# A change to a kernel

A Trainium2 kernel in raw Bass. Each change is traced through the code before it is run; then its result is given, and at the end why.

## The inputs

From the reference program:

~~~python
D_MODEL = 1024
BATCH = 1
SEQ = 512
DEPTH = 2
RET_HEADS = 4
RET_DK = 128
RET_DV = 128
FOX_HEADS = 8
FOX_DH = 64
D_FF = 2816
CHUNK = 128
Q_BLOCK = 128
ROPE_BASE = 10000.0
EPS = 1e-6
RET_QK = RET_HEADS * RET_DK
RET_V = RET_HEADS * RET_DV
FOX_W = FOX_HEADS * FOX_DH
IN_SPLITS = (RET_QK, RET_QK, RET_V, RET_V, FOX_W, FOX_W, FOX_W, FOX_HEADS, D_MODEL, D_MODEL)
IN_COLS = sum(IN_SPLITS)
BLOCK = 128
NORM_EPS = 1e-6
SWA_WINDOW = 128
SWA_HEADS = 4
SWA_KV_HEADS = 2
SWA_HEAD_DIM = 64
CONV_WIDTH = 256
CONV_K = 3
MLA_HEADS = 4
MLA_Q_RANK = 256
MLA_KV_RANK = 128
MLA_NOPE_DIM = 64
MLA_ROPE_DIM = 32
MLA_V_DIM = 64
ROPE_THETA = 10000.0
SB_HEADS = 4
SB_HEAD_DIM = 64
GROUP_WIDTH = 256
N_GROUPS = 4
D_MIX = GROUP_WIDTH * N_GROUPS
A_Q = SWA_HEADS * SWA_HEAD_DIM
A_KV = SWA_KV_HEADS * SWA_HEAD_DIM
SB_W = SB_HEADS * SB_HEAD_DIM
D_IN = int(sum(IN_SIZES))
SPLIT_IDX = [int(v) for v in np.cumsum(IN_SIZES)[:-1]]
_drawn_inputs = setup_inputs
def setup_inputs(seed=0):
    out = dict(first_inputs(seed))
    for name, value in second_inputs(seed + 1).items():
        if name != "x":
            out[name + "_2"] = value
    return out
def setup_inputs(seed=0):
    import zlib
    import numpy as np
    out = dict(_drawn_inputs(seed))
    spreads = {}
    factors = {'ret_norm': 3.362,
     'norm_ffn2': 2.733,
     'attn_sinks_2': 8.0,
     'conv_b_2': 8.0,
     'mla_q_norm_2': 5.922,
     'mla_kv_norm_2': 3.596}
    for name, (base, spread) in spreads.items():
        noise = np.random.default_rng([zlib.crc32(name.encode()), seed]).standard_normal(out[name].shape)
        drawn = base * np.exp(spread * noise) if base else spread * noise
        out[name] = __import__('jax').numpy.asarray(drawn.astype(out[name].dtype))
    for name, factor in factors.items():
        out[name] = (out[name] * factor).astype(out[name].dtype)
    return out
~~~

## The kernel

This version passes the check below. Parts that the changes do not touch are left out, as marked.

~~~python
from contextlib import ExitStack
import numpy as np
import concourse.bass as bass
import concourse.mybir as mybir
F32 = mybir.dt.float32
F32R = mybir.dt.float32r
I32 = mybir.dt.int32
BF16 = mybir.dt.bfloat16
ALU = mybir.AluOpType
ACT = mybir.ActivationFunctionType
AX_X = mybir.AxisListType.X
P = 128
D, S, DEPTH, F = 1024, 512, 2, 2816
KD = D // P
TT = S // P
KF = F // P
RH, RDK = 4, 128
# ... lines 18 to 22 left out
MH, M_NOPE, M_ROPE, M_V, QR, KVR = 4, 64, 32, 64, 256, 128
# ... lines 24 to 30 left out
TM_COLS = KR_AT + KR_W
EPS = 1e-6
NEG = -1e31
UNITS = 8
# ... lines 35 to 41 stand in the diff
PLAINS = (6, 4, 4, 4)
SEVENS = tuple(KF - n for n in PLAINS)
PLAIN_AT = tuple(sum(PLAINS[:f]) for f in range(2 * DEPTH))
SEVEN_AT = tuple(sum(SEVENS[:f]) for f in range(2 * DEPTH))
# ... lines 46 to 67 left out
BT_CONV = BT_DK + 2
BT_GATE = BT_CONV + 6
BT_WOUT = BT_GATE + KD
LAYER2 = BT_WOUT + KD
SECOND = DEPTH * LAYER1
# ... lines 73 to 89 left out
class At:
    def __init__(self, four, more):
        self.four, self.more = four, more
    def __add__(self, panels):
        return At(self.four, self.more + panels)
    def fours(self, count):
        return At(self.four + count, self.more)
    @property
    def slot(self):
        return self.more % SLOTS
    def done(self, panels=1):
        return self.four * SLOTS + (self.more + panels)
    @property
    def raw(self):
        return self.more % RAW_SLOTS
    def landed(self):
        return (self.four * (SLOTS // RAW_SLOTS) + (self.more // RAW_SLOTS + 1)) * 16
class Steps:
    def __init__(self, sem, *names, started=0):
        self.sem, self.names, self.n, self.started = sem, names, len(names), started
    def at(self, round_, name):
        return self.sem, round_ * self.n + (self.names.index(name) + 1 + self.started)
    def before(self, round_):
        return self.sem, round_ * self.n + self.started
def build(nc, stream, x_in, vec, const, mask, decay, rope, ff_w, pos, rows, out):
    ctx = ExitStack()
    with ctx:
# ... lines 117 to 120 left out
        def sem(name):
            return ctx.enter_context(nc.semaphore(name))
        psum = ctx.enter_context(nc.psum_tensor("bank", [P, 8 * S], F32))
        bank = [psum[:, i * S:(i + 1) * S] for i in range(8)]
# ... lines 125 to 136 left out
        rstd = sb("rstd", [P, S])
        stds = sb("stds", [P, 2 * TT])
        std_col, std2 = stds[:, 0:TT], stds[:, TT:2 * TT]
        cols = sb("cols", [P, 2 * TT])
        rstd_col, r1_col = cols[:, 0:TT], cols[:, TT:2 * TT]
        raw = sb("raw", [P, RAW_SLOTS, PANEL])
        gap("wl", 192)
        wl = sb("wl", [P, SLOTS, PANEL], F32R)
        wh = sb("wh", [P, SLOTS, PANEL], F32R)
# ... lines 146 to 331 left out
        g_post = sb("g_post", [P, D], F32, out_mem)
        g_next = sb("g_next", [P, D], F32, out_mem)
        hn = sb("hn", [P, 2, D], F32, out_mem)
# ... lines 335 to 338 left out
        zrest, zstd, zinv, xsum, xstd, xinv = (sb(name, [P, TT], F32, out_mem)
                                               for name in ("zrest", "zstd", "zinv", "xsum", "xstd", "xinv"))
        gap("ygh", 352, out_mem)
        ygh = sb("ygh", [P, KD, S], F32R, out_mem)
        ygl = sb("ygl", [P, KD, S], F32R, out_mem)
        out_mem.close()
        hyb.close()
# ... lines 346 to 363 stand in the diff
        fin_sq = Steps(sem("final_squares_act"), "SQ")
        fin_acc = Steps(sem("final_squares_dve"), "ACC")
        fin_sd = Steps(sem("final_act"), "S2")
        fin_r = Steps(sem("final_dve"), "R1", "A", "B", "R2")
        fin_x = Steps(sem("final_x_dve"), "X")
        chain_col_pe = Steps(sem("chain_col_pe"), "COL")
        chain_bc_pe = Steps(sem("chain_bc_pe"), "BC")
        chain_sd = Steps(sem("chain_act"), "SD")
        chain = Steps(sem("chain_dve"), "RC", "H", "L", "DH", "DG", "RB")
# ... lines 373 to 383 left out
        gated = Steps(sem("gate_act"), "S")
# ... lines 385 to 388 left out
        ffs = Steps(sem("forget_dve"), "H", "L", "Z", "ZB", "LF", "C", "CH", "CL0", "CL1")
# ... lines 390 to 393 left out
        ret_sc, ret_pv, ret_tr = (Steps(sem(f"ret_{k}_pe"), "P") for k in ("scores", "values", "turned"))
        ret = Steps(sem("ret_dve"), "Q", "QC", "QS", "QR", "K", "KC", "KS", "KR", "G0", "P0", "P1", "P2", "P3", "G1")
        ret_end = Steps(ret.sem, "Q", "QC", "QS", "QR", "K", "KC", "KS", "KR", "P0", "P1", "P2", "P3", "G0", "G1")
        ret_n = Steps(sem("ret_norm_dve"), "RC", "N0", "N1", "N2", "N3")
        ret_y = Steps(sem("ret_out_dve"), "Y", "YL")
        ret_sw = Steps(sem("ret_swap_act"), "Q0", "Q1", "K0", "K1")
        ret_sq = Steps(sem("ret_norm_act"), "S0", "S1", "S2", "S3", "SD")
        ret_h = Steps(sem("ret_out_act"), "YH")
        fx_set = sem("fox_set_dve")
        fx_s = [Steps(sem(f"fox_scores_{e}_pe"), "P") for e in "ab"]
        fx_v = Steps(sem("fox_values_pe"), "P")
        fx_t = [Steps(sem(f"fox_turned_{e}_pe"), "T0", "T1", "T2") for e in "ab"]
        fx_q = Steps(sem("fox_qk_dve"), "Q", "K")
# ... lines 407 to 412 left out
        fx_x = [Steps(sem(f"fox_exp_{e}_act"), "X1", "X0") for e in "ab"]
# ... lines 414 to 423 left out
        mla = Steps(sem("mla_q_dve"), "Z", "KC", "KM", "KR", *[f"{w}{h}" for h in range(MH) for w in "CSR"])
# ... lines 425 to 429 left out
        conv = Steps(sem("conv_dve"), "C", "X", "U", "A", "B", "D", "G", "Y")
        mla_sc = Steps(sem("mla_scores_pe"), "SC")
        mla_mx = Steps(sem("mla_max_dve"), "M", "N")
        mla_ex = Steps(sem("mla_exp_act"), "X")
# ... lines 434 to 445 left out
        swa_ex = Steps(sem("swa_exp_act"), "X", "K")
# ... lines 447 to 450 left out
        swa_dve = Steps(sem("swa_values_dve"), "E", "Q", "R")
        swa_ev = Steps(sem("swa_turned_probs_act"), "E0")
        sb_sc = Steps(sem("stick_scores_pe"), "Z")
# ... lines 454 to 473 left out
        out_sq = Steps(sem("out_squares_act"), "H", "Q0", "Q1", "Q2", "Q3")
        out_sd = Steps(sem("out_std_act"), "SD")
        out_rest = Steps(sem("out_rest_dve"), "B")
        post = Steps(sem("post_dve"), "RC", "Z0", "Z1", "X")
        next_sq = Steps(sem("next_act"), "Q", "SD")
        next_h = Steps(sem("next_dve"), "RC", "H")
# ... lines 480 to 484 left out
        HALVES = (slice(0, FDH), slice(FDH, P))
# ... lines 486 to 489 left out
        KEY_ROWS = slice(64, 64 + KR_W)
# ... lines 491 to 494 left out
        STICK_BANKS = ((2, 3, 4), (1, 5, 0))
        PIECES = ((0, 0, 512), (1, 512, 512), (2, 1024, 256))
        FILL_BANK = (0, 1, 0, 1, 0, 1, 0, 1, 7, 7, 7, 7, 7, 6)
# ... lines 498 to 504 stand in the diff
            rest = KF - KT_MAJOR
            return range(d * rest // UNITS, (d + 1) * rest // UNITS)
        def place(name, q):
            b = 4 * (1 - q)
            at = {"Q4": b * S, "Q3": b * S + HALF, "Q7": (b + 1) * S, "Q5": (b + 1) * S + HALF,
                  "Q2": (b + 2) * S, "Q6": (b + 2) * S + HALF, "Q1": 7 * S + q * HALF}[name]
            return slice(at, at + HALF)
        def two_places(a, b, q):
            a, b = place(a, q).start, place(b, q).start
            return psum[:, a:2 * b - a].rearrange("p (t c) -> p t c", c=b - a)[:, :, 0:HALF]
        def twice(t):
            return t.rearrange("p (t c) -> p t c", t=1).to_broadcast([P, 2, t.shape[1]])
        def block_at(base, name, c):
            s, half = {"A11": (0, 0), "A22": (0, 1), "S3": (1, 0), "S1": (1, 1), "A12": (2, c % 2),
                       "S2": (3, 0), "S4": (3, 1)}[name]
            return (base + s).slot, slice(half * BLOCK, (half + 1) * BLOCK)
# ... lines 521 to 533 left out
                return xh[:, U_FIRST + kt, :], xl[:, U_FIRST + kt, :]
            return urh[:, kt - KT_MAJOR, :], url[:, kt - KT_MAJOR, :]
        def hidden_ahead(kt):
            return [k for k in (kt + U_FIRST, kt + U_FIRST + 2 if kt >= KT_MAJOR - 2 else KF) if k < KF]
# ... lines 538 to 552 stand in the diff
            with sp.Fori(1, N_PANELS // RAW_SLOTS) as g:
                for n in range(RAW_SLOTS):
                    sp.wait_ge(split_lo, g * RAW_SLOTS + (n + 1 - RAW_SLOTS))
                    sp.dma_start(raw[:, n, :], stream[g * RAW_SLOTS + n]).then_inc(raw_in[n], 16)
# ... lines 557 to 565 stand in the diff
        def _(gp):
            starts = [At(l * (LAYER1 // SLOTS), a) for l in range(DEPTH) for a in (0, AT_FFN2)]
            def load(f, c):
                at = starts[f] + 2 * (PLAINS[f] + c)
# ... lines 570 to 574 left out
                gp.dma_start(s31[:, c % 2, :, :], stream[at.done(0)].rearrange("p (a b) -> p a b", b=BLOCK))\
                  .then_inc(sum_load, 16)
            def add(f, c):
                at = starts[f] + 2 * (PLAINS[f] + c) + 1
                gp.wait_ge(sum_load, (SEVEN_AT[f] + c + 1) * 16)
                gp.dma_start(s31[:, c % 2, :, :], twice(stream[at.done(0)][:, 0:BLOCK]), accum_op=ALU.add)\
                  .then_inc(sum_add[c % 2], 16)
            for f in range(2 * DEPTH):
                load(f, 0)
                for c in range(SEVENS[f]):
                    add(f, c)
# ... lines 586 to 588 left out
        def _(pe):
# ... lines 590 to 596 left out
            def panel_ready(at):
                pe.wait_ge(split_lo, at.done())
# ... lines 599 to 617 left out
            def ffn_in(f, n, idx, first_banks):
                late = n == 0
                def pair(j, at, it, first):
                    q = 2 * (j % 2)
                    a, b = (bank[i] for i in (first_banks if first and j == 0 else (q, q + 1)))
                    if first:
                        if j < 2:
                            pe.wait_ge(*resid.at(n * KD + (1 if j == 0 else KD - 1), "X"))
# ... lines 626 to 634 stand in the diff
                                last = mm3(o[:], ((at + half).slot, unit(side * 4 + i)), xh[:, k, :], xl[:, k, :],
                                           k == 0, k == KD - 1)
                        last.then_inc(panel_done, 1)
                        if first and j == late:
                            if half == 1:
                                chain_bc(n, 7)
                            else:
                                if late:
                                    pe.wait_ge(const_in, 16)
                                chain_col(n, 6)
                for j in range(PLAINS[f]):
                    pair(j, idx + 2 * j, PLAIN_AT[f] + j, j < 2 + late)
            def ffn_seven(f, idx):
                base = idx + 2 * PLAINS[f]
                def product(q, name, c, weights, moving):
                    s, cols = block_at(base, weights, c)
# ... lines 651 to 998 left out
            def hybrid(m):
                q0 = At(0, SECOND + m * LAYER2)
# ... lines 1001 to 1201 left out
                for group in ((0,), (1,), (2, 3)) if m < DEPTH - 1 else ((0,), (1,), (2,), (3,)):
                    for j, k in enumerate(READY):
# ... lines 1204 to 1206 left out
                        for t in group:
                            last = by_token(bank[OUT_BANKS[1][t]][:], t, k, ygh, ygl, at, c, j == 0, j == KD - 1)
# ... lines 1209 to 1217 left out
                for t, tiles, turned in ((0, first, None), (1, first, None), (0, rest, 2), (1, rest, None),
                                         (2, first, 3), (2, rest, None), (3, first, None), (3, rest, None)):
                    pe.wait_ge(*next_lo.at(t, "AB"[tiles is rest]))
                    for k in tiles:
                        at = q0 + LAYER2 + k // 2
                        panel_ready(at)
                        c = slice(k % 2 * S, k % 2 * S + TM_COLS)
                        last = by_token(bank[4 + t][:, 0:TM_COLS], t, k, xh, xl, at, c, k == 0, k == KD - 1)
                        if t == TT - 1 and k % 2 == 1:
# ... lines 1227 to 1233 stand in the diff
                p0 = At(l * (LAYER1 // SLOTS), 0)
                ffn_in(l * 2, l * 3, p0, FIRST_BANKS[0])
                ffn_seven(l * 2, p0)
                ffn_out(l * 2, p0 + FFN_IN)
                n = l * 3 + 1
                for t in range(TT):
                    pe.wait_ge(*resid.at(n * KD + t, "X"))
# ... lines 1241 to 1250 left out
                for k in range(KD):
                    c = slice(k * FF_W, k * FF_W + P)
# ... lines 1253 to 1271 left out
        def _(act):
            def high(at, first=False):
                act.wait_ge(raw_in[at.raw], at.landed())
                if not first:
                    act.wait_ge(panel_done, at.done(1 - SLOTS))
                act.activation(wh[:, at.slot, :], raw[:, at.raw, :], ACT.Copy).then_inc(split_hi, 1)
            def squares(n, after=None):
                for d in range(KD):
                    act.wait_ge(*resid.at(n * KD + d, "X"))
# ... lines 1281 to 1292 left out
            def ffn_in(f, idx):
                late = f == 0
# ... lines 1295 to 1297 left out
                def high_a(i, c):
                    at = panel_at(base, i, c)
                    act.wait_ge(raw_in[at.raw], at.landed())
                    act.wait_ge(panel_done, base.done(-3) if i is None and c == 0 else at.done(-1))
                    act.activation(wh[:, base.slot, :], raw[:, at.raw, :], ACT.Copy).then_inc(split_hi, 1)
                def high_a12(i, c):
                    at = panel_at(base, i, c) + 1
                    act.wait_ge(raw_in[at.raw], at.landed())
                    act.wait_ge(panel_done, base.done(-1) if i is None and c < 2 else at.done(-3))
                    s, cols = block_at(base, "A12", c)
                    act.activation(wh[:, s, cols], raw[:, at.raw, BLOCK:PANEL], ACT.Copy).then_inc(split_hi, 1)
                def high_s24(i, c):
                    act.wait_ge(split_lo, panel_at(base, i, c).done(2))
# ... lines 1311 to 1314 left out
                    act.activation(wh[:, (base + 3).slot, :], s24[:].rearrange("p a b -> p (a b)"), ACT.Copy).then_inc(w_hi.sem, 1)
                def high_s31(i, c):
# ... lines 1317 to 1321 left out
                    act.activation(wh[:, (base + 1).slot, :], s31[:, c % 2, :, :].rearrange("p a b -> p (a b)"), ACT.Copy)                       .then_inc(w_hi.sem, 1)
# ... lines 1323 to 1574 left out
            def hybrid(m):
                q0 = At(0, SECOND + m * LAYER2)
                def ahead(tile, tiles=1):
                    for i in range(tile, tile + tiles):
                        if q0.more + i + LEAD < N_PANELS:
                            high(q0 + i + LEAD)
# ... lines 1581 to 1636 left out
                for h in range(MH):
# ... lines 1638 to 1653 left out
                    act.activation(prt[:, h % 2, 6 * P:10 * P], bank[6][:], ACT.Copy).then_inc(mla_ev.sem, 1)
                    act.wait_ge(*mla_pe.at(it, "T2"))
                    act.activation(prt[:, h % 2, P:3 * P], bank[5][:, 0:2 * P], ACT.Copy).then_inc(mla_ev.sem, 1)
# ... lines 1657 to 1669 left out
                for h in range(SWH):
# ... lines 1671 to 1676 left out
                    act.activation(prt[:, h % 2, 4 * P:8 * P], bank[6][:], ACT.Copy).then_inc(swa_ev.sem, 1)
# ... lines 1678 to 1696 left out
                for h in range(BH):
# ... lines 1698 to 1716 left out
                    act.activation(y_sb[:, :, h * BDH:(h + 1) * BDH],
                                   bank[6][:, 0:TT * BDH].rearrange("p (t c) -> p t c", c=BDH),
                                   ACT.Copy).then_inc(sb_act.sem, 1)
# ... lines 1720 to 1725 left out
                def gate_hi(j):
                    act.wait_ge(*gate_y.at(m * KD + j, "Y"))
                    act.activation(ygh[:, READY[j], :], yg[:, j % 2, :], ACT.Copy).then_inc(gate_h.sem, 1)
                for d in range(KD):
                    act.wait_ge(*gate_in.at(m * KD + d, "G"))
                    act.activation(gates[:, d, :], gates[:, d, :], ACT.Silu).then_inc(gate_s.sem, 1)
                    if d == 1:
                        gate_hi(0)
# ... lines 1734 to 1748 stand in the diff
                                          accum_out=zsum[:, 0, t:t + 1])
                last.then_inc(out_sq.sem, 1)
                act.wait_ge(sqrt_set, m + (DEPTH + 1))
                def out_std(t):
                    if t < TT - 1:
                        act.wait_ge(*out_pe.at(m, f"T{t}"))
                    else:
                        act.wait_ge(panel_done, (q0 + BT_WOUT).done(KD))
                    act.activation(gates[:, TT + t, :], bank[OUT_BANKS[1][t]][:], ACT.Square,
                                   accum_out=zsum[:, 1, t:t + 1]).then_inc(out_sq.sem, 1)
                    act.wait_ge(*out_rest.at(m, "B"))
                    act.wait_ge(*out_sq.at(m, f"Q{t}"))
                    act.activation(zstd[:, t:t + 1], zsum[:, 1, t:t + 1], ACT.Sqrt, bias=zrest[:, t:t + 1],
                                   scale=1.0 / D).then_inc(out_sd.sem, 1)
                def next_std(t):
                    act.wait_ge(*post.at(m * TT + t, "X"))
                    squares = slice(t % 2 * 2, t % 2 * 2 + 2)
# ... lines 1766 to 1768 left out
                    act.wait_ge(*next_sq.at(t, "Q"))
                    act.activation(xstd[:, t:t + 1], xsum[:, t:t + 1], ACT.Sqrt, bias=eps[:], scale=1.0 / D)\
                       .then_inc(next_sq.sem, 1)
                def next_high(t):
                    act.wait_ge(*next_tr.at(t, "T"))
                    for c in range(2):
                        act.activation(xh[:, c * (KD // 2):(c + 1) * (KD // 2), t * P:(t + 1) * P],
                                       bank[OUT_BANKS[c][t]][:].rearrange("p (d c) -> p d c", c=P), ACT.Copy)\
# ... lines 1777 to 1786 left out
                ahead(BT_WOUT + 5, 2)
                next_high(1)
                out_std(2)
                out_std(3)
                ahead(BT_WOUT + 7, 2)
                next_std(2)
# ... lines 1793 to 1810 stand in the diff
            high(At(0, 1 + LEAD))
            high(At(0, 2 + LEAD))
            act.wait_ge(const_in, 16)
# ... lines 1814 to 1820 left out
            for l in range(DEPTH):
                p0 = At(l * (LAYER1 // SLOTS), 0)
                ffn_in(l * 2, p0)
                ffn_out(l * 2, l * 3 + 1, p0 + FFN_IN)
                act.wait_ge(*resid.at((l * 3 + 1) * KD + KD - 1, "X"))
# ... lines 1826 to 1858 left out
        def _(dve):
            def low(at):
                dve.wait_ge(split_hi, at.done())
                dve.tensor_tensor(wl[:, at.slot, :], raw[:, at.raw, :], wh[:, at.slot, :].bitcast(F32),
                                  ALU.subtract).then_inc(split_lo, 1)
            def prepare(n, d, g):
                gain = gains2[:, d:d + 1] if n == FINAL else vecs[:, g * KD + d:g * KD + d + 1]
                dve.wait_ge(*resid.at(n * KD + d, "X"))
                dve.tensor_scalar(xh[:, d, :], x[:, d, :], gain, None, ALU.mult).then_inc(prep.sem, 1)
                dve.wait_ge(*prep.at(n * KD + d, "XH"))
                dve.scalar_tensor_tensor(out=xl[:, d, :], in0=x[:, d, :], scalar=gain,
                                         in1=xh[:, d, :].bitcast(F32), op0=ALU.mult,
                                         op1=ALU.subtract).then_inc(prep.sem, 1)
            def add_squares(n, d):
# ... lines 1873 to 1875 left out
                else:
                    dve.wait_ge(*acc.at(n * KD + d - 1, "ACC"))
                    dve.tensor_tensor(ssq[:], ssq[:], (sq, diag)[d % 2][:], ALU.add).then_inc(acc.sem, 1)
# ... lines 1879 to 1900 left out
            def norm_chain(n, b, between=None):
                dve.wait_ge(*chain_sd.at(n, "SD"))
# ... lines 1903 to 1912 left out
            def ffn_in(f, n, idx, first_banks):
                late = n == 0
# ... lines 1915 to 1942 left out
                def sum_2(i, c):
# ... lines 1944 to 1947 left out
                    dve.tensor_tensor(s24[:, 0, :], s31[:, c % 2, 1, :], raw[:, at.raw, 0:BLOCK], ALU.add)                       .then_inc(split_lo, 1)
                def low_a12(i, c):
                    at = panel_at(base, i, c) + 1
                    dve.wait_ge(split_hi, at.done(1))
                    s, cols = block_at(base, "A12", c)
                    dve.tensor_tensor(wl[:, s, cols], raw[:, at.raw, BLOCK:PANEL], wh[:, s, cols].bitcast(F32),
                                      ALU.subtract)
                def sum_4(i, c):
                    at = panel_at(base, i, c) + 1
                    dve.wait_ge(split_lo, at.done(0))
                    dve.tensor_tensor(s24[:, 1, :], s24[:, 0, :], raw[:, at.raw, BLOCK:PANEL], ALU.add)                       .then_inc(split_lo, 1)
                def low_s24(i, c):
                    dve.wait_ge(*w_hi.at(r(i, c), "S24"))
                    dve.tensor_tensor(wl[:, (base + 3).slot, :], s24[:].rearrange("p a b -> p (a b)"), wh[:, (base + 3).slot, :].bitcast(F32),
                                      ALU.subtract).then_inc(w_lo.sem, 1)
                def low_s31(i, c):
                    dve.wait_ge(*w_hi.at(r(i, c), "S31"))
                    dve.tensor_tensor(wl[:, (base + 1).slot, :], s31[:, c % 2, :, :].rearrange("p a b -> p (a b)"),
                                      wh[:, (base + 1).slot, :].bitcast(F32), ALU.subtract).then_inc(w_lo.sem, 1)
                def add_a(i, c):
# ... lines 1968 to 1970 left out
                    dve.tensor_tensor(gate_w2[:, q, 0:3:2, :], two_places("Q2", "Q6", q), twice(first_out[:, q, :]),
                                      ALU.add).then_inc(added.sem, 1)
                def add_b(i, c):
# ... lines 1974 to 1976 left out
                    dve.tensor_tensor(w34[:], two_places("Q7", "Q5", q), twice(gate_w2[:, q, 2, :]), ALU.add)                       .then_inc(added.sem, 1)
                def add_c(i, c):
# ... lines 1979 to 1981 left out
                    dve.tensor_tensor(gate_w2[:, q, 1, :], psum[:, place("Q3", q)], w34[:, 1, :], ALU.add)                       .then_inc(added.sem, 1)
                def add_d(i, c):
                    dve.tensor_tensor(up[:], two_places("Q4", "Q5", c % 2), twice(w34[:, 0, :]), ALU.add)                       .then_inc(added.sem, 1)
                def hidden_tile(i, c):
                    dve.wait_ge(*gated.at(r(i, c), "S"))
# ... lines 1987 to 2011 left out
                if PLAINS[f] == 4:
# ... lines 2013 to 2033 left out
                    low_a(None, 0)
                    sum_2(None, 0)
                    moving_low("T3", XN[0, 1], "HT3")
# ... lines 2037 to 2044 stand in the diff
                    if not late:
                        low(idx + 4)
                        low(idx + 5)
# ... lines 2048 to 2098 left out
            def hidden_low(f, kt):
                dve.wait_ge(*u_hi.at(f * KF + kt, "H"))
                h, l = u_place(kt)
                dve.tensor_tensor(l, hid[:, kt, :], h.bitcast(F32), ALU.subtract).then_inc(u_lo.sem, 1)
            def ffn_out(f, n, idx):
# ... lines 2104 to 2118 left out
                for d in range(KD):
# ... lines 2120 to 2125 left out
                    dve.scalar_tensor_tensor(out=x[:, d, :], in0=bank[(4 + d) % 8][:], scalar=0.5,
                                             in1=x[:, d, :], op0=ALU.mult, op1=ALU.add).then_inc(resid.sem, 1)
# ... lines 2128 to 2133 left out
            def ret_norm(it):
                dve.wait_ge(*ret_sq.at(it, "SD"))
# ... lines 2136 to 2397 left out
            def hybrid(m):
                q0 = At(0, SECOND + m * LAYER2)
                def ahead(tile, tiles=1):
                    for i in range(tile, tile + tiles):
                        if q0.more + i + LEAD < N_PANELS:
                            low(q0 + i + LEAD)
# ... lines 2404 to 2534 left out
                def gate_load(g):
                    dve.wait_ge(panel_done, (q0 + BT_GATE + g).done())
                    normed(gates[:, g, :], bank[FILL_BANK[6 + g]][:], gate_in)
                    if g < KD - 2:
                        ahead(BT_GATE + g)
# ... lines 2540 to 2574 left out
                for h in range(SWH):
# ... lines 2576 to 2588 left out
                    dve.wait_ge(*swa_dve.at(it, "Q"))
                    dve.reciprocal(sinv[:, h, :], ssum[:, h % 2, :]).then_inc(swa_dve.sem, 1)
# ... lines 2591 to 2598 left out
                    if h == SWH - 1:
                        dve.wait_ge(*gn_act.at(m, "Q1"))
                        dve.tensor_tensor(cgs[:], cgs[:], cxs[:], ALU.add).then_inc(gn.sem, 1)
# ... lines 2602 to 2617 left out
                dve.reciprocal(ginv[:, 0:2, :], gstd[:, 0:2, :]).then_inc(gn.sem, 1)
# ... lines 2619 to 2628 left out
                dve.reciprocal(ginv[:, 2:4, :], gstd[:, 2:4, :]).then_inc(gn.sem, 1)
# ... lines 2630 to 2632 left out
                def gated(j):
                    d, it = READY[j], m * KD + j
                    if j >= 2:
                        dve.wait_ge(*gate_l.at(it - 2, "L"))
                    if d // 2 == 1:
                        if d == 2:
                            dve.wait_ge(*gn_pe.at(m, "BC"))
                            for c in range(2):
                                dve.scalar_tensor_tensor(out=y_conv[:, c, :], in0=y_conv[:, c, :],
                                                         scalar=vecs[:, bass.ds(m * KD + (V_GRP + 2 + c), 1)],
                                                         in1=bank[0][:], op0=ALU.mult, op1=ALU.mult)\
                                   .then_inc(gn.sem, 1)
                        dve.wait_ge(*gn.at(m, f"B{d - 2}"))
                        dve.tensor_tensor(yg[:, j % 2, :], y_conv[:, d - 2, :], gates[:, d, :], ALU.mult)\
                           .then_inc(gate_y.sem, 1)
                    else:
                        i = (0, None, 1, 2)[d // 2]
                        dve.wait_ge(*gate_s.at(m * KD + d, "S"))
                        dve.wait_ge(*gn_pe.at(m, f"T{i}"))
                        dve.scalar_tensor_tensor(out=yg[:, j % 2, :], in0=bank[GROUP_BANKS[i][d % 2]][:],
                                                 scalar=vecs[:, bass.ds(m * KD + (V_GRP + d), 1)], in1=gates[:, d, :],
                                                 op0=ALU.mult, op1=ALU.mult).then_inc(gate_y.sem, 1)
                def gated_lo(j):
                    dve.wait_ge(*gate_h.at(m * KD + j, "H"))
                    dve.tensor_tensor(ygl[:, READY[j], :], yg[:, j % 2, :], ygh[:, READY[j], :].bitcast(F32),
# ... lines 2658 to 2678 stand in the diff
                    if m < DEPTH - 1 and t >= 2:
                        dve.wait_ge(*next_tr.at(t - 2, "T"))
                    for c in range(2):
# ... lines 2682 to 2693 stand in the diff
                                      hn[:, t % 2, :].rearrange("p (a s) -> p a s", s=S), ALU.add)\
                       .then_inc(post.sem, 1)
                def next_normed(t):
                    dve.wait_ge(*next_sq.at(t, "SD"))
                    dve.reciprocal(xinv[:, t:t + 1], xstd[:, t:t + 1]).then_inc(next_h.sem, 1)
                    dve.wait_ge(*next_h.at(t, "RC"))
                    dve.scalar_tensor_tensor(out=hn[:, t % 2, :],
# ... lines 2701 to 2703 left out
                def next_low(t):
                    for c in range(2):
                        tiles, tok = slice(c * (KD // 2), (c + 1) * (KD // 2)), slice(t * P, (t + 1) * P)
                        dve.wait_ge(*next_hi.at(t, "AB"[c]))
                        dve.tensor_tensor(xl[:, tiles, tok],
                                          bank[OUT_BANKS[c][t]][:].rearrange("p (d c) -> p d c", c=P),
                                          xh[:, tiles, tok].bitcast(F32), ALU.subtract).then_inc(next_lo.sem, 1)
# ... lines 2711 to 2719 left out
                ahead(BT_WOUT + 5, 2)
                next_low(1)
                residual(2)
                ahead(BT_WOUT + 7, 2)
                next_normed(2)
                residual(3)
                next_low(2)
# ... lines 2727 to 2745 stand in the diff
            for d in range(KD):
                add_squares(0, d)
                if d == 3:
                    low(At(0, LEAD))
            low(At(0, 1 + LEAD))
            low(At(0, 2 + LEAD))
# ... lines 2752 to 2757 left out
            for l in range(DEPTH):
                p0 = At(l * (LAYER1 // SLOTS), 0)
# ... lines 2760 to 2765 left out
                dve.tensor_tensor(ffl[:], ffraw[:], ffh[:].bitcast(F32), ALU.subtract).then_inc(ffs.sem, 1)
# ... lines 2767 to 2777 left out
                dve.tensor_tensor(fz[0:FF_W], bank[4][0:FF_W, :], rstd[0:FF_W, :], ALU.mult).then_inc(ffs.sem, 1)
                dve.wait_ge(*ffs.at(l, "Z"))
                dve.tensor_scalar(fz[0:FF_W], fz[0:FF_W], vecs[0:FF_W, bass.ds(l + V_BF, 1)], None, ALU.add)\
                   .then_inc(ffs.sem, 1)
                for h in range(RH):
# ... lines 2783 to 2786 left out
                    if h == 0:
                        dve.wait_ge(*ffs_act.at(l, "LN"))
                        dve.scalar_tensor_tensor(out=fz[0:FF_W], in0=fz[0:FF_W], scalar=0.0, in1=fa[0:FF_W],
                                                 op0=ALU.min, op1=ALU.subtract).then_inc(ffs.sem, 1)
                        dve.wait_ge(*ffs.at(l, "LF"))
                        dve.tensor_tensor_scan(cum[0:FF_W, :], ones[0:FF_W, 0:1].to_broadcast([FF_W, S]), fz[0:FF_W], 0.0,
                                               ALU.mult, ALU.add).then_inc(ffs.sem, 1)
# ... lines 2794 to 2800 left out
                    elif h == 1:
                        dve.wait_ge(*ffs.at(l, "CL1"))
                        for e, half in enumerate(HALVES[::-1]):
                            dve.memset(qlc[half, e, :].bitcast(F32), -FDH ** 0.5).then_inc(fx_set, 1)
                            dve.memset(kgh[half, e, :].bitcast(F32), 0.0).then_inc(fx_set, 1)
# ... lines 2806 to 2809 left out
                for d in range(KD):
                    dve.wait_ge(panel_done, (p0 + AT_WOUT + d).done())
                    dve.tensor_tensor(x[:, d, :], bank[2 + 3 * (d % 2)][:], x[:, d, :], ALU.add).then_inc(resid.sem, 1)
# ... lines 2813 to 2822 left out
            for d in range(1, KD):
# ... lines 2824 to 2826 left out
                dve.tensor_tensor(x2[:, 0, :], x2[:, 0, :], x2[:, d, :], ALU.add).then_inc(fin_acc.sem, 1)
            def both_norms(between):
                dve.wait_ge(*chain_sd.at(FINAL, "SD"))
                dve.reciprocal(r1_col, std_col).then_inc(fin_r.sem, 1)
# ... lines 2831 to 2835 left out
                dve.reciprocal(std2, std_col).then_inc(fin_r.sem, 1)
# ... lines 2837 to 2846 left out
def table_of_constants():
# ... lines 2848 to 2854 left out
    half = M_ROPE // 2
# ... lines 2856 to 2876 left out
def rope_table():
    half = RDK // 2
# ... lines 2879 to 2893 left out
    both = w_in.reshape(2, KD // 2, P, 2, KF, P).transpose(4, 0, 2, 3, 1, 5)
    both = both.reshape(2 * KF, P, 2, BLOCK)
# ... lines 2896 to 2898 left out
    both = both.reshape(2 * KF, P, PANEL)
# ... lines 2900 to 2903 left out
def first_layer(a, l):
# ... lines 2905 to 2910 left out
    late = ret[-2:].copy()
# ... lines 2912 to 2918 left out
def second_layer(a, l):
# ... lines 2920 to 2923 left out
    half = M_ROPE // 2
# ... lines 2925 to 2939 left out
def kernel(**inputs):
# ... lines 2941 to 2945 left out
    stream = np.concatenate(panels)
# ... lines 2947 to 2982 left out
~~~

## The check

Each version is built for the chip and then run in the instruction-level simulator with its race detector on. The run must end, and the outputs must be finite and agree with the reference within bounds. A version can fail by a data race, a semaphore race, a deadlock, NaN or inf, wrong values, a read of memory that it has not written, or a refusal by the build. The simulator fills memory that was never written with NaN and refuses most reads of bytes that still belong to an earlier tile. The race detector takes semaphore waits and drains, with what follows from them, as order. Queue order serves between TensorE's matmuls and transposes, except in the row-tile case below; on another engine it does not order a compute instruction's write after an earlier compute instruction's read, whatever the distance. It also counts as data races, when nothing orders them, two engines on one PSUM bank and 32-partition quadrant, reads included; two matmuls from different row tiles of one tiling mode into one bank and quadrant; and two Pool instructions in which different Q7 cores both read or both write the same 16 partitions, the cores being counted from each operand's start partition. A wait on an engine's compute instruction covers its earlier compute instructions. Most reads of SBUF or PSUM bytes last written under another tensor's name are refused, padding included.

## Change 1, to the kernel above

~~~diff
--- before.py
+++ after.py
@@ -35,7 +35,7 @@
 PANEL = UNITS * P
 RAW_SLOTS, SLOTS = 2, 4
 LEAD = 3
-X_PARTS = 4
+X_PARTS = (0, 1, 2, 4, 6, KD)
 KT_MAJOR = 16
 HALF = S // 2
 BLOCK = PANEL // 2
@@ -346,18 +346,19 @@
         raw_in = [sem(f"raw_in{i}") for i in range(RAW_SLOTS)]
         split_hi, split_lo = sem("split_hi_act"), sem("split_lo_dve")
         panel_done = sem("panel_done")
-        x_part = [sem(f"x_part{i}") for i in range(X_PARTS)]
+        raw_half = sem("raw_half")
+        x_part = [sem(f"x_part{i}") for i in range(len(X_PARTS) - 1)]
         vec_in, const_in, pos_in = sem("vec_in"), sem("const_in"), sem("pos_in")
         mask_in = sem("mask_in")
         tab_in = sem("tab_in")
         memsets = sem("memsets")
         mask_set = sem("mask_set")
         stored = sem("stored")
-        half_tile = sem("half_tile_dve")
+        tail = Steps(sem("last_tile_dve"), "G0", "G1", "RC", "X0", "X1")
         resid = Steps(sem("residual_dve"), "X")
         prep = Steps(sem("prep_dve"), "XH", "XL")
         acc = Steps(sem("squares_dve"), "ACC")
-        warm_set = sem("warm_set_dve")
+        start_set = Steps(sem("start_dve"), "WARM", "HALF")
         start_h = sem("start_operand_act")
         prep_sq = Steps(sem("prep_act"), "SQ")
         gains_set = sem("both_gains_dve")
@@ -498,7 +499,7 @@
         CONV_TILES = 3 * (CONV_W // P)
         GROUP_BANKS = ((4, 5), (0, 1), (2, 3))
         OUT_BANKS = ((4, 5, 6, 7), (0, 1, 2, 3))
-        X_TURNED = ((0, 1, 2), (3, 4, 5), (6, None, 7))
+        X_TURNED = ((0, 1, None), (2, 3, 4), (5, None, 6), (7, None, None))
         OFF = (0, 512, 896, 1152)
         FIRST_BANKS = ((4, 5), (4, 0))
         def rest_done(d):
@@ -538,15 +539,21 @@
         def u_free(idx, kt):
             before = kt - U_FIRST - U_RING if kt < KT_MAJOR else kt - KT_MAJOR + U_FIRST
             return idx.done(before + 1)
+        def x_tiles(i):
+            return slice(X_PARTS[i], X_PARTS[i + 1])
+        def first_panel(t, part):
+            cols = slice(part * 2 * P, (part + 1) * 2 * P)
+            return t.rearrange("p (s c) -> p s c", c=BLOCK)[:, :, cols]
         block = ctx.enter_context(nc.Block())
         @block.sync
         def _(sp):
-            sp.dma_start(raw[:, 0, :], stream[0]).then_inc(raw_in[0], 16)
+            sp.dma_start(first_panel(raw[:, 0, :], 0), first_panel(stream[0], 0)).then_inc(raw_half, 16)
             sp.dma_start(vecs[:], vec).then_inc(vec_in, 16)
+            sp.dma_start(first_panel(raw[:, 0, :], 1), first_panel(stream[0], 1)).then_inc(raw_in[0], 16)
+            sp.dma_start(x[:, x_tiles(2), :], x_in[:, x_tiles(2), :]).then_inc(x_part[2], 16)
             sp.dma_start(raw[:, 1, :], stream[1]).then_inc(raw_in[1], 16)
-            for i in range(X_PARTS // 2, X_PARTS):
-                d = slice(i * KD // X_PARTS, (i + 1) * KD // X_PARTS)
-                sp.dma_start(x[:, d, :], x_in[:, d, :]).then_inc(x_part[i], 16)
+            for i in (3, 4):
+                sp.dma_start(x[:, x_tiles(i), :], x_in[:, x_tiles(i), :]).then_inc(x_part[i], 16)
             sp.dma_start(cst[:], const).then_inc(const_in, 16)
             sp.dma_start(mask32[:], mask).then_inc(mask_in, 16)
             sp.dma_start(posi[:], pos).then_inc(pos_in, 16)
@@ -557,9 +564,9 @@
             for t in range(TT - 1):
                 sp.wait_ge(*post.at((DEPTH - 1) * TT + t, "X"))
                 sp.dma_start(out[t], x[:, 2 * t:2 * t + 2, :]).then_inc(stored, 16)
-            sp.wait_ge(half_tile, 1)
+            sp.wait_ge(*tail.at(0, "X0"))
             sp.dma_start(out[TT - 1, :, 0], x[:, KD - 2, :]).then_inc(stored, 16)
-            sp.wait_ge(*post.at(DEPTH * TT - 1, "X"))
+            sp.wait_ge(*tail.at(0, "X1"))
             sp.dma_start(out[TT - 1, :, 1], x[:, KD - 1, :]).then_inc(stored, 16)
             sp.wait_ge(stored, 16 * (TT + 1))
         @block.gpsimd
@@ -626,9 +633,15 @@
                     else:
                         pe.wait_ge(*fin.at(it - 2, "B"))
                     for half in range(2):
-                        panel_ready(at + half)
+                        begins = late and j == half == 0
+                        if begins:
+                            pe.wait_ge(*start_set.at(0, "HALF"))
+                        else:
+                            panel_ready(at + half)
                         for i in range(KD // 2):
                             k = half * (KD // 2) + i
+                            if begins and i == 2:
+                                panel_ready(at)
                             if first and j == 0:
                                 x_ready(n, k)
                             for side, o in enumerate((a, b)):
@@ -1227,7 +1240,7 @@
                             last.then_inc(panel_done, 1)
                     if turned:
                         turn_next(turned)
-            pe.wait_ge(warm_set, 1)
+            pe.wait_ge(*start_set.at(0, "WARM"))
             for _ in range(5):
                 pe.matmul(bank[7][:], rstd[:, 0:P], rstd[:], start=True, stop=True)
             for l in range(DEPTH):
@@ -1734,15 +1747,22 @@
                         gate_hi(1)
                     elif d == 5:
                         ahead(BT_GATE + KD - 2)
+                        gate_hi(2)
                     elif d == 6:
+                        gate_hi(3)
                         ahead(BT_GATE + KD - 1)
-                for j in range(2, KD):
-                    gate_hi(j)
+                gate_hi(4)
+                ahead(BT_WOUT)
+                gate_hi(5)
+                gate_hi(6)
+                ahead(BT_WOUT + 1)
+                gate_hi(7)
                 act.activation(root[:], eps[:], ACT.Sqrt).then_inc(sqrt_set, 1)
+                ahead(BT_WOUT + 2)
                 act.dma_start(g_post[:], rows[2 * m]).then_inc(rows_in, 16)
                 if m < DEPTH - 1:
                     act.dma_start(g_next[:], rows[2 * m + 1]).then_inc(rows_in, 16)
-                ahead(BT_WOUT, KD // 2 + 1)
+                ahead(BT_WOUT + 3, 2)
                 act.wait_ge(panel_done, (q0 + BT_WOUT).done(KD // 2))
                 for t in range(TT):
                     last = act.activation(gates[:, t, :], bank[OUT_BANKS[0][t]][:], ACT.Square,
@@ -1793,18 +1813,21 @@
                 next_high(2)
                 next_std(3)
                 next_high(3)
-            for i in range(X_PARTS // 2):
-                d = slice(i * KD // X_PARTS, (i + 1) * KD // X_PARTS)
-                act.dma_start(x[:, d, :], x_in[:, d, :]).then_inc(x_part[i], 16)
+            for i in range(2):
+                act.dma_start(x[:, x_tiles(i), :], x_in[:, x_tiles(i), :]).then_inc(x_part[i], 16)
             act.wait_ge(memsets, 1)
             act.activation(start_a[:], eps[:], ACT.Copy).then_inc(rg_act.sem, 1)
-            high(At(0, 0), True)
+            act.wait_ge(raw_half, 16)
+            act.activation(first_panel(wh[:, 0, :], 0), first_panel(raw[:, 0, :], 0), ACT.Copy).then_inc(start_h, 1)
             act.wait_ge(vec_in, 16)
             for d in range(KD):
-                if d % (KD // X_PARTS) == 0:
-                    act.wait_ge(x_part[d * X_PARTS // KD], 16)
+                if d in X_PARTS:
+                    act.wait_ge(x_part[X_PARTS.index(d)], 16)
                 act.activation(xh[:, d, :], x[:, d, :], ACT.Copy, scale=vecs[:, d:d + 1]).then_inc(start_h, 1)
-                if d == 2:
+                if d == 1:
+                    act.wait_ge(raw_in[0], 16)
+                    act.activation(first_panel(wh[:, 0, :], 1), first_panel(raw[:, 0, :], 1), ACT.Copy).then_inc(split_hi, 1)
+                if d == 3:
                     high(At(0, 1), True)
             high(At(0, 2), True)
             squares(0, lambda d: d == 3 and high(At(0, 3), True))
@@ -2037,8 +2060,8 @@
                     moving_low("T4", XN[1, 0], "HT4")
                     low_a12(None, 0)
                     sum_4(None, 0)
+                    low_s31(None, 0)
                     evicted(3)
-                    low_s31(None, 0)
                     product(3)
                 else:
                     evicted(0)
@@ -2658,21 +2681,45 @@
                                       ALU.subtract).then_inc(gate_l.sem, 1)
                 gated(0)
                 gated(1)
-                for j in range(2, KD):
-                    gated_lo(j - 2)
-                    if j == 2:
-                        gate_load(KD - 1)
-                    gated(j)
-                    if j in (2, 3):
-                        ahead(BT_GATE + KD - 4 + j)
-                gated_lo(KD - 2)
-                gated_lo(KD - 1)
-                ahead(BT_WOUT, KD // 2 + 1)
+                gated_lo(0)
+                gated_lo(1)
+                gate_load(KD - 1)
+                gated(2)
+                gated(3)
+                ahead(BT_GATE + KD - 2)
+                gated_lo(2)
+                gated(4)
+                gated_lo(3)
+                ahead(BT_GATE + KD - 1)
+                gated(5)
+                gated_lo(4)
+                ahead(BT_WOUT)
+                gated(6)
+                gated_lo(5)
+                ahead(BT_WOUT + 1)
+                gated(7)
+                gated_lo(6)
+                gated_lo(7)
+                ahead(BT_WOUT + 2, 3)
                 dve.wait_ge(*out_sq.at(m, "H"))
                 dve.tensor_scalar(zrest[:], zsum[:, 0, :], 1.0 / D, EPS, ALU.mult, ALU.add).then_inc(out_rest.sem, 1)
                 dve.wait_ge(rows_in, (3 if m else 2) * 16)
                 def residual(t):
                     it = m * TT + t
+                    if it == DEPTH * TT - 1:
+                        for c in range(2):
+                            if c:
+                                dve.wait_ge(panel_done, (q0 + BT_WOUT).done(KD))
+                            dve.tensor_tensor(hn[:, t % 2, c * S:(c + 1) * S], bank[OUT_BANKS[c][t]][:],
+                                              g_post[:, c * S:(c + 1) * S], ALU.mult).then_inc(tail.sem, 1)
+                        dve.wait_ge(*out_sd.at(it, "SD"))
+                        dve.reciprocal(zinv[:, t:t + 1], zstd[:, t:t + 1]).then_inc(tail.sem, 1)
+                        dve.wait_ge(*tail.at(0, "RC"))
+                        for c in range(2):
+                            dve.scalar_tensor_tensor(out=x[:, 2 * t + c, :], in0=hn[:, t % 2, c * S:(c + 1) * S],
+                                                     scalar=zinv[:, t:t + 1], in1=x[:, 2 * t + c, :],
+                                                     op0=ALU.mult, op1=ALU.add).then_inc(tail.sem, 1)
+                        return
                     dve.wait_ge(*out_sd.at(it, "SD"))
                     dve.reciprocal(zinv[:, t:t + 1], zstd[:, t:t + 1]).then_inc(post.sem, 1)
                     dve.wait_ge(*post.at(it, "RC"))
@@ -2682,12 +2729,6 @@
                         dve.scalar_tensor_tensor(out=hn[:, t % 2, c * S:(c + 1) * S], in0=bank[OUT_BANKS[c][t]][:],
                                                  scalar=zinv[:, t:t + 1], in1=g_post[:, c * S:(c + 1) * S],
                                                  op0=ALU.mult, op1=ALU.mult).then_inc(post.sem, 1)
-                        if it == DEPTH * TT - 1:
-                            dve.wait_ge(*post.at(it, f"Z{c}"))
-                            dve.tensor_tensor(x[:, 2 * t + c, :], x[:, 2 * t + c, :], hn[:, t % 2, c * S:(c + 1) * S],
-                                              ALU.add).then_inc((half_tile, post.sem)[c], 1)
-                    if it == DEPTH * TT - 1:
-                        return
                     dve.wait_ge(*post.at(it, "Z1"))
                     tile = slice(2 * t, 2 * t + 2)
                     dve.tensor_tensor(x[:, tile, :], (x if m else xt)[:, tile, :],
@@ -2727,19 +2768,27 @@
                 next_normed(3)
                 next_low(3)
             dve.memset(eps[:], EPS).then_inc(memsets, 1)
-            dve.memset(rstd[:], 0.0).then_inc(warm_set, 1)
+            dve.memset(rstd[:], 0.0).then_inc(start_set.sem, 1)
             dve.memset(start_d[:, KD:KD + 1], 0.0).then_inc(rg.sem, 1)
-            low(At(0, 0))
+            def low_half(part):
+                dve.tensor_tensor(first_panel(wl[:, 0, :], part), first_panel(raw[:, 0, :], part),
+                                  first_panel(wh[:, 0, :], part).bitcast(F32), ALU.subtract)\
+                   .then_inc((start_set.sem, split_lo)[part], 1)
+            dve.wait_ge(start_h, 1)
+            low_half(0)
             dve.wait_ge(vec_in, 16)
             for d in range(KD):
-                if d % (KD // X_PARTS) == 0:
-                    dve.wait_ge(x_part[d * X_PARTS // KD], 16)
+                if d in X_PARTS:
+                    dve.wait_ge(x_part[X_PARTS.index(d)], 16)
                 dve.memset(start_d[:, d:d + 1], 0.0).then_inc(resid.sem, 1)
                 dve.memset(start_l[:, d:d + 1], 0.0).then_inc(prep.sem, 1)
-                dve.wait_ge(start_h, d + 1)
+                dve.wait_ge(start_h, d + 2)
                 dve.scalar_tensor_tensor(out=xl[:, d, :], in0=x[:, d, :], scalar=vecs[:, d:d + 1],
                                          in1=xh[:, d, :].bitcast(F32), op0=ALU.mult,
                                          op1=ALU.subtract).then_inc(prep.sem, 1)
+                if d == 1:
+                    dve.wait_ge(split_hi, 1)
+                    low_half(1)
                 if d == 3:
                     low(At(0, 1))
             low(At(0, 2))
~~~

### Trace

1. The hunks, in order.
 - `X_PARTS` becomes boundaries (0,1,2,4,6,8).
 - Semaphores: `raw_half` is new and `x_part` has five entries. `tail` ("G0","G1","RC","X0","X1") replaces `half_tile`, and `start_set` ("WARM","HALF") replaces `warm_set`.
 - `X_TURNED` goes from three groups to four.
 - `x_tiles` and `first_panel` are new, and sync loads panel 0 in two halves and `x` in five parts.
 - The last two stores wait on `tail` X0 and X1.
 - The PE starts its first panel on HALF and takes `panel_ready` at i == 2. The warm-up waits on WARM.
 - ACT spreads `gate_hi` and `ahead` through the gate loop, and its start is halved (`start_h` +1).
 - DVE moves `low_s31(None, 0)` before `evicted(3)`, unrolls the gate loop, gives the last `residual` its own branch, and gets `low_half`.

2. Halved panel, shapes. `first_panel` with BLOCK = 512 views 1024 columns as [P, 2, 512] and takes columns 0–255 or 256–511 of each half. The PE reads `unit(side * 4 + i)`; for i = 0, 1 that is units 0, 1, 4, 5, so columns 0–255 and 512–767. This is exactly part 0.

3. Halved panel, semaphores. `start_set.sem` is 1 after the `rstd` memset and 2 after `low_half(0)`, so HALF = 2 and WARM = 1 fit. `low_half(0)` follows `dve.wait_ge(start_h, 1)`, and ACT raised that after `raw_half` 16. Part 1 raises `split_hi` to 1, then `low_half(1)` raises `split_lo` to 1, which is `At(0, 0).done()`. The sync loop at g = 1, n = 0 waits for `split_lo` 1 before refilling `raw[:, 0, :]`. That point follows both ACT reads and both DVE reads, so the refill is ordered.

4. Start loop. Trips at d = 0, 1, 2, 4, 6 wait for `x_part` 0 to 4; ACT issues 0 and 1, sync issues 2, 3 and 4 before any sync wait. `start_h` is 1 + (d + 1) = d + 2, matching DVE. At d = 1 DVE waits for `split_hi` 1, which ACT raises in its own d = 1 trip. At d = 3, `low(At(0, 1))` needs `split_hi` 2, which ACT gives in its d = 3 trip. No cycle appears. Whether another hidden line waits on `start_h` is not shown.

5. `X_TURNED`: its users are left out, so the printed lines decide nothing. Each of tiles 0–7 occurs once in the new tuple.

6. `low_s31(None, 0)` earlier: it waits for `w_hi` "S31". Slot base + 1 last held panel base − 3, the second panel of pair 2, while `evicted(3)` concerns pair 3. The ACT order around `high_s31` is left out; no fault can be drawn from the printed lines.

7. Gate reorder, is there a cycle? DVE: `gated(0)`, `gated(1)`, lo(0), lo(1), load(7), `gated(2)`, `gated(3)`, `ahead(BT_GATE + 6)`, lo(2), `gated(4)`, lo(3), `ahead(BT_GATE + 7)`, `gated(5)`, lo(4), `ahead(BT_WOUT)`, `gated(6)`, lo(5), `ahead(BT_WOUT + 1)`, `gated(7)`, and the rest. Each `gated(j)`, j >= 2, waits for `gate_l` of j − 2, always earlier in that list.
 ACT's `gate_hi(2)` at d = 5 needs `gated(2)`, hence the Silu of `READY[2]`; `READY` is left out, and the wait is met if that tile is at most 5. `gate_hi(3)` at d = 6 comes after Silu 6, and `gated(3)` precedes DVE's `gated_lo(2)`.

8. Panels in the same region. `ahead(BT_WOUT + 1)` raises panel WOUT + 4, which needs `panel_done` of WOUT + 0, hence `ygl` of the first two `READY` tiles. Those come from lo(0) and lo(1), long done. ACT does this after `gate_hi(6)`, and `gated(6)` stands before DVE's `ahead(BT_WOUT + 1)`. The totals agree: ACT 1 + 1 + 1 + 2 = 5 panels, DVE 1 + 1 + 3 = 5, as in the old `KD // 2 + 1`.

9. Last tile, m = 1, t = 3, it = 7. The removed lines took with them the order "SD, then RC, then read both banks". The new branch first does, for c = 0, `tensor_tensor(hn[:, 1, 0:S], bank[OUT_BANKS[0][3]][:], ...)`, which is bank 7. ACT's squares of bank 7 ended before `out_sq` "H", for which DVE waited. Is the overwrite of `hn[:, 1]` ordered after the read in `residual(1)`? `residual(2)` waits `post.at(it, "RC")`, a later DVE increment on the same semaphore, so that read is covered.

10. For c = 1 DVE waits only `dve.wait_ge(panel_done, (q0 + BT_WOUT).done(KD))` and then reads `bank[OUT_BANKS[1][3]]`, which is bank 3, all 128 partitions. Who else touches bank 3 then? ACT's `out_std(3)` takes `act.wait_ge(panel_done, (q0 + BT_WOUT).done(KD))` and runs `act.activation(gates[:, TT + t, :], bank[OUT_BANKS[1][t]][:], ACT.Square, ...)`, also bank 3, all partitions. Both are released by the same PE increment.

11. Does any line order these two reads? DVE's wait on ACT's result, `dve.wait_ge(*out_sd.at(it, "SD"))`, stands after both G0 and G1. In the other direction, ACT before that Square waits on nothing of `tail`; `out_rest` "B" comes later in `out_std` and was raised long before G1. Earlier DVE waits reach only `out_sd` of t = 2, which precedes the Square of t = 3 on ACT. So neither read is ordered before the other. The Trainium skill's PSUM page says two engines on one bank and quadrant collide, ScalarE read with VectorE read included, and that colliding reads mostly return wrong data. The old branch was safe because SD followed the Square.

12. Rest of the tail. RC is waited before the two `scalar_tensor_tensor` steps, and that wait covers G0 and G1. X0 = 4 and X1 = 5 match the two stores. Operands are legal: one PSUM input in each product, and a [P, 1] scalar.

13. Weighing. The unordered pair on bank 3 holds on every schedule, since the two engines share one release and nothing else. The places with hidden lines (`READY`, `X_TURNED`, `high_s31`) show no printed fault. The forecast is a data race: a PSUM bank conflict between ACT's Square and DVE's G1 product in the last tile.

Verdict before the run: it fails with a data race (chance of passing: 6 in 100).

### Result

The version failed with a data race.

~~~text
PsumBankConflict: PSUM bank conflict (core 0): Activation READ(bank) and the earlier DVE READ(bank) both use PSUM bank 3, partitions 0-31, and nothing orders them: the earlier instruction is DVE instruction #2699 and engine Activation is only synchronized with DVE instructions through #2685.
Prior Instruction I-20203 : DVE TensorTensor wait:S[panel_done]>=460 out=[dt.float32@hn_set+1536:[[2048, 128], [1, 512]]] in=[dt.float32@bank_set+1536:[[4096, 128], [1, 512]], dt.float32@g_post_set+512:[[1024, 128], [1, 512]]] op=AluOpType.mult  update:S[last_tile_dve]++1
Current Instruction I-15429 : ACT Activation wait:S[panel_done]>=460 out=[dt.float32@gates_set+3584:[[4096, 128], [1, 512]], dt.float32@zsum_set+7:[[8, 128], [1, 1]]] in=[dt.float32@bank_set+1536:[[4096, 128], [1, 512]], 0, 1, 0] func=ActivationFunctionType.Square  update:S[out_squares_act]++1
~~~

## Trying a fix

Steps 10 and 11 found it: G1 (I-20203) and ACT's Square (I-15429) share `panel_done` >= 460 and read bank 3 (offset 1536) unordered. The repair can put G1 after that Square; waiting for `out_sq` "Q3" instead does so and keeps G1 ahead of SD.

~~~diff
--- before.py
+++ after.py
@@ -2710,5 +2710,5 @@
                         for c in range(2):
                             if c:
-                                dve.wait_ge(panel_done, (q0 + BT_WOUT).done(KD))
+                                dve.wait_ge(*out_sq.at(m, "Q3"))
                             dve.tensor_tensor(hn[:, t % 2, c * S:(c + 1) * S], bank[OUT_BANKS[c][t]][:],
                                               g_post[:, c * S:(c + 1) * S], ALU.mult).then_inc(tail.sem, 1)
~~~

Q3 is raised when the Square of bank 3 completes, and ACT starts that Square only after `panel_done` 460, so G1 follows both the matmuls and ACT's read. No cycle is added: the SD of the same tile, already awaited, itself waits for Q3. G0 reads bank 7, behind "H". The remaining risk is a second fault in the hidden lines around `X_TURNED`, `high_s31` or `READY`. Chance of passing: 87 in 100.

The patched version passed the check.

The run confirms that G1 placed after ACT's Square of bank 3 passes the check; the patched version was not run on a chip. This cures the fault and gives up only the overlap of G1 with that Square. "keeps G1 ahead of SD" holds for DVE's wait on SD only: nothing orders G1 before ACT's Sqrt. G0 needs no mending, since "H" covers bank 7. The other hunks passed together, none tested alone.

## Why change 1 failed

The deciding rule is that two engines may not be unordered on one PSUM bank and 32-partition quadrant, reads included. It is in the check's text, and the Trainium skill's PSUM page agrees. Before the change, `residual` waited on `out_sd` "SD", which ACT's Sqrt raises after waiting for `Q{t}`, before DVE read either bank. On a chip the two reads could collide and return wrong data if they overlap in time (not run).

The trace in hindsight. The forecast was right, and steps 10 and 11 decided it. One remark in step 9 is inexact: the removed lines held no wait on "SD" or "RC". Those waits still stand in `residual`, and the new branch returns before reaching them. The forecast does not rest on that remark. Step 1 is also wrong that sync loads `x` in five parts: sync loads parts 2, 3 and 4, and ACT loads parts 0 and 1, as step 4 says.

Step 8's "hence `ygl` of the first two `READY` tiles" rested on left-out lines, since the panel-to-tile mapping of that product is not printed. Steps 5, 6 and 7 left `X_TURNED`'s users, the order around `high_s31` and the contents of `READY` open.

The patched version keeps the start halves, the gate reorder, the earlier `low_s31` and `X_TURNED`, so the check found no fault in them.

To carry over. When a PSUM read is moved ahead of a wait on another engine's result, check whether that wait also kept the two engines' reads of the bank apart; a shared wait on the producer does not order two readers.
